# A change to a kernel

A Trainium2 kernel in raw Bass. Each change is traced through the code before it is run; then its result is given, and at the end why.

## The inputs

From the reference program:

~~~python
D_MODEL = 1024
BATCH = 1
SEQ = 2048
DEPTH = 2
N_A_LAYERS = DEPTH // 2
N_B_LAYERS = DEPTH - N_A_LAYERS
CONV_WIDTH = 3
N_HEADS = 8
HEAD_DIM = 64
ATT_WIDTH = N_HEADS * HEAD_DIM
Q_BLOCK = 128
RMS_EPS = 1e-6
DEPTH_2 = 1
D_MIX = 1024
POOL_WINDOWS = (2, 4, 8, 16)
POOL_WIDTH = 512
POOL_GROUP = POOL_WIDTH // len(POOL_WINDOWS)
N_KV_HEADS = 2
ATTN_WIDTH = N_HEADS * HEAD_DIM
KV_WIDTH = N_KV_HEADS * HEAD_DIM
N_IDX_HEADS = 8
IDX_DIM = 64
TOPK_MAX = 256
ROPE_THETA = 10000.0
EPS = 1e-6
SPLITS = (POOL_WIDTH, POOL_WIDTH, ATTN_WIDTH, KV_WIDTH, KV_WIDTH, ATTN_WIDTH,
          N_IDX_HEADS * IDX_DIM, IDX_DIM, N_IDX_HEADS)
D_IN_PROJ = 2888
_drawn_inputs = setup_inputs
def setup_inputs(seed=0):
    out = dict(first_inputs(seed))
    for name, value in second_inputs(seed + 1).items():
        if name != "x":
            out[name + "_2"] = value
    return out
def setup_inputs(seed=0):
    import zlib
    import numpy as np
    out = dict(_drawn_inputs(seed))
    spreads = {}
    factors = {'norm_kv': 6.591, 'norm_b': 6.823, 'b_ada_2': 5.373, 'q_norm_w_2': 8.0, 'k_norm_w_2': 8.0}
    for name, (base, spread) in spreads.items():
        noise = np.random.default_rng([zlib.crc32(name.encode()), seed]).standard_normal(out[name].shape)
        drawn = base * np.exp(spread * noise) if base else spread * noise
        out[name] = __import__('jax').numpy.asarray(drawn.astype(out[name].dtype))
    for name, factor in factors.items():
        out[name] = (out[name] * factor).astype(out[name].dtype)
    return out
~~~

## The kernel

This version passes the check below. Parts that the changes do not touch are left out, as marked.

~~~python
import math
import concourse.bass as bass
import numpy as np
from concourse import mybir
from collections import namedtuple
from contextlib import ExitStack, contextmanager
F32 = mybir.dt.float32
F32R = mybir.dt.float32r
ALU = mybir.AluOpType
ACT = mybir.ActivationFunctionType
P = 128
SEQ, DM = 2048, 1024
TILES = SEQ // P
KC = DM // P
NT = SEQ // 512
# ... lines 16 to 19 left out
    def sb(self, name, shape, dt=F32):
        return self.ctx.enter_context(self.nc.sbuf_tensor("s_" + name, shape, dt, side=self.side))
    def ps(self, name, shape, dt=F32):
# ... lines 23 to 26 left out
PART = HALF_SEQ // 2
# ... lines 28 to 46 left out
def load_pair(eng, raw, landed, w_in_a, g):
# ... lines 48 to 50 left out
    for slot, of in ((M.A11_B11, one[0]), (M.A21, two[0]), (M.A22_T4, two[1]), (M.A12_B21, one[1])):
        eng.dma_start(raw[:, slot], of).then_inc(landed, 16)
def phase_mixer(nc, sem, x, norm_a, w_in_a, conv_a, w_out_a, ident, xt_hi, xt_lo, early_raw, late_raw, x_late, y_t, y_out, space, landed, split, next_product, acc, pt, rows):
# ... lines 54 to 64 left out
    with ExitStack() as ctx:
        al = Alloc(nc, ctx)
# ... lines 67 to 84 left out
        first = al.sb("mx_first", [P, PART])
# ... lines 86 to 94 left out
        ps = [*(of[:].rearrange("p (a n) -> p a n", a=2) for of in acc), *(of[:].rearrange("p a k n -> p a (k n)") for of in pt)]
        x_in = [sem(f"nx_x_in{j}") for j in range(2)]
        norm_in, ready = sem("nx_norm_in"), sem("nx_ready")
        squared, rooted, inverted, normed = sem("nx_squared"), sem("nx_rooted"), sem("nx_inverted"), sem("nx_normed")
        transposed, taken, made = sem("nx_transposed"), sem("nx_taken"), sem("nx_made")
        early_hi, early_lo = sem("nx_early_hi"), sem("nx_early_lo")
        row_in, col_in, row_squared, row_rooted, row_inverted, row_normed = (sem("mx_row_" + of) for of in ("in", "col_in", "squared", "rooted", "inverted", "normed"))
# ... lines 102 to 104 left out
        cw_in, summed, hi_done, lo_done, product = sem("mx_cw_in"), sem("mx_summed"), sem("mx_hi_done"), sem("mx_lo_done"), sem("mx_product")
# ... lines 106 to 131 left out
        def _(sp):
# ... lines 133 to 157 left out
            def load_next(part):
                sp.wait_ge(lo_done, MULTS * (END + part))
                sp.dma_start(raw[part][:].rearrange("p (c a) k n -> p c (a k n)", a=2),
                             w_out_a.rearrange("(h c p) n -> h p c n", h=2, p=P)[part]).then_inc(w_in[part], 16)
# ... lines 162 to 209 left out
        def _(act):
            nc.scalar.preload_act_table(ACT.Sqrt)
            act.wait_ge(ready, 3)
            def square(i):
                j = i % 2
                act.wait_ge(x_in[j], 32 * (i // 2 + 1))
                for s in range(2):
# ... lines 217 to 219 left out
                    nc.scalar.activation(xn[:, j, s], xin[:, j, s], ACT.Square, accum_out=ss[:, j, s:s + 1]).then_inc(squared, 1)
                    act.wait_ge(squared, 2 * i + s + 1)
                    nc.scalar.activation(root[:, j, s:s + 1], ss[:, j, s:s + 1], ACT.Sqrt, bias=eps, scale=1.0 / DM).then_inc(rooted, 1)
# ... lines 223 to 243 left out
            def split_hi(g, m):
                if m in (M.A11_B11, M.A12_B21, M.A22_T4):
                    act.wait_ge(w_in[g % 2], 64 * (g // 2 + 1))
                else:
                    act.wait_ge(summed, 4 * g + (1, 2, 3, 4)[(M.S1_T1, M.S2_T2, M.S3_T3, M.S4_B22).index(m)])
# ... lines 249 to 263 left out
            def keep_first(g):
# ... lines 265 to 267 left out
                nc.scalar.activation(first[:], bank_of(ps, g, M.A11_B11), ACT.Copy).then_inc(first_kept, 1)
# ... lines 269 to 313 left out
        def _(dve):
            def norm(i):
                j = i % 2
                for s in range(2):
                    dve.wait_ge(rooted, 2 * i + s + 1)
# ... lines 319 to 321 left out
            def factors(w, done, before, b12):
                nc.vector.tensor_tensor(w[:, M.S1_T1], b12, w[:, M.A11_B11], ALU.subtract).then_inc(done, 1)
                nc.vector.tensor_tensor(w[:, M.S3_T3], w[:, M.S4_B22], b12, ALU.subtract).then_inc(done, 1)
                dve.wait_ge(done, before + 2)
                nc.vector.tensor_tensor(w[:, M.S2_T2], w[:, M.S4_B22], w[:, M.S1_T1], ALU.subtract).then_inc(done, 1)
                dve.wait_ge(done, before + 3)
# ... lines 328 to 353 left out
            def add_up(g, n):
# ... lines 355 to 358 left out
                if n == 1:
                    dve.wait_ge(summed, 4 * g + 1)
# ... lines 361 to 363 left out
                if n == 3:
                    dve.wait_ge(summed, 4 * g + 2)
                    ins = nc.vector.tensor_tensor(w[:, M.S4_B22], w[:, M.A12_B21], w[:, M.S2_T2], ALU.subtract)
                ins.then_inc(summed, 1)
# ... lines 368 to 379 left out
            def combine(g, m):
# ... lines 381 to 384 left out
                if m == M.S2_T2:
                    dve.wait_ge(first_kept, g + 1)
                    nc.vector.tensor_tensor(u2[:], b, first[:], ALU.add).then_inc(u2_made, 1)
# ... lines 388 to 390 left out
                if m == M.A12_B21:
                    nc.vector.tensor_tensor(upper[:, 0:PART], b, first[:], ALU.add).then_inc(c11_left, 1)
# ... lines 393 to 541 left out
    def at(name, offset, slot, shape, dt=F32):
# ... lines 543 to 545 left out
def make_factors(nc, dve, slot, done, before, b12):
# ... lines 547 to 549 left out
    dve.wait_ge(done, before + 2)
    nc.vector.tensor_tensor(slot(M.S2_T2), slot(M.S4_B22), slot(M.S1_T1), ALU.subtract).then_inc(done, 1)
    dve.wait_ge(done, before + 3)
    nc.vector.tensor_tensor(slot(M.A22_T4), slot(M.S2_T2), slot(M.A12_B21), ALU.subtract).then_inc(done, 1)
class ProjectSpace:
    MOD = 3 * DM // 2
    STEPS = 2 * KC
    AHEAD_BLOCKS = ((slice(0, 3), slice(3, KH)), (slice(0, KH),))
    def __init__(self, nc, sem, at_hi):
        KB = 1024
        S, UNIT = 8 * KB, P // 2
        hi, lo, rest = (at_hi + n * MULTS * S for n in range(3))
        block = [P, KH, PART]
        def at(name, offset, shape, dt=F32):
# ... lines 564 to 568 left out
        self.first, self.u2 = (at(of, hi + 3 * S + (4 + 2 * n) * KB, [P, PART]) for n, of in enumerate(("first", "u2")))
# ... lines 570 to 581 left out
        self.scale, self.c_col, self.ones, self.oa_small = small[:, 0:2 * KC], small[:, 2 * KC:3 * KC], small[:, 3 * KC:3 * KC + 1], small[:, 3 * KC + 1:]
        self.w_in, self.norms_in = [sem(f"pb_w_in{j}") for j in range(2)], sem("pb_norms_in")
        self.scaled, self.summed, self.w_hi_done, self.w_lo_done = sem("pb_scaled"), sem("pb_summed"), sem("pb_w_hi"), sem("pb_w_lo")
# ... lines 585 to 599 left out
    def scale_weights(self, nc, act, g, half):
        M = Strassen
        act.wait_ge(self.w_in[g % 2], 64 * (g // 2 + 1))
        act.wait_ge(self.norms_in, 32)
        first, last = ((M.A11_B11, M.A21), (M.A12_B21, M.A22_T4))[half]
# ... lines 605 to 608 left out
    def add_up(self, nc, dve, g, n):
# ... lines 610 to 614 left out
        if n == 1:
            dve.wait_ge(self.summed, 4 * g + 1)
# ... lines 617 to 619 left out
        if n == 3:
            dve.wait_ge(self.summed, 4 * g + 2)
            ins = nc.vector.tensor_tensor(w[:, M.S4_B22], w[:, M.A12_B21], w[:, M.S2_T2], ALU.subtract)
        ins.then_inc(self.summed, 1)
    def split_hi(self, nc, act, g, m):
        act.wait_ge(self.summed, 4 * (g + 1))
# ... lines 626 to 669 left out
def out_a_programs(nc, sem, x, y_t, y_stored, ident, space, landed, split, product, acc, pt, x1, h_late, proj, weights, norms, c_in, w_ada, b_ada, mod_kept):
# ... lines 671 to 681 left out
    added, squared, rooted = sem("oa_added"), sem("oa_squared"), sem("oa_rooted")
# ... lines 683 to 691 left out
    def sync(sp):
# ... lines 693 to 704 left out
        for n in range(TILES):
# ... lines 706 to 718 left out
            if n == 9:
# ... lines 720 to 723 left out
                with nc.allow_non_contiguous_dma(reason="a norm's weight, once"):
                    for which, norm in enumerate(norms):
                        sp.dma_start(proj.scale[:, which * KC:which * KC + KC], norm.rearrange("(k p) -> p k", p=P)).then_inc(proj.norms_in, 16)
# ... lines 727 to 731 left out
    def gpsimd(pool):
        nc.gpsimd.memset(eps, EPS).then_inc(ready, 1)
        nc.gpsimd.memset(proj.ones, 1.0).then_inc(proj.mod_ready, 1)
# ... lines 735 to 737 left out
    def scalar(act):
# ... lines 739 to 746 left out
        def stats(n):
# ... lines 748 to 752 left out
            nc.scalar.activation(xn[:, j], xin[:, j], ACT.Square, accum_out=ss[:, j:j + 1]).then_inc(squared, 1)
            act.wait_ge(squared, n + 1)
            nc.scalar.activation(root[:, j:j + 1], ss[:, j:j + 1], ACT.Sqrt, bias=eps, scale=1.0 / DM).then_inc(rooted, 1)
# ... lines 756 to 798 left out
    def vector(dve):
# ... lines 800 to 808 left out
        def norm(n):
            j = n % DEEP
            dve.wait_ge(rooted, n + 1)
# ... lines 812 to 880 left out
def project_programs(nc, sem, proj, acc, pt, weights, h_late, out_t, mod_kept, mod_row, next_space):
# ... lines 882 to 892 left out
    first, u2, u3, upper, lower, mod, ones, MOD = proj.first, proj.u2, proj.u3, proj.upper, proj.lower, proj.mod, proj.ones, proj.MOD
    u4 = upper[:, PART:]
    sums, turned = ([of[:].rearrange(f"{dims} -> p a ({inner})", a=2) for of in banks] for banks, dims, inner in ((acc, "p (a n)", "n"), (pt, "p a k n", "k n")))
    ps = [sums[0], turned[0], sums[1], turned[1]]
# ... lines 897 to 970 left out
    def scalar(act):
# ... lines 972 to 981 left out
        def keep_first(g):
# ... lines 983 to 985 left out
            nc.scalar.activation(first[:], bank_of(ps, g, M.A11_B11), ACT.Copy).then_inc(first_kept, 1)
# ... lines 987 to 1020 left out
    def vector(dve):
# ... lines 1022 to 1029 left out
        def combine(g, m):
# ... lines 1031 to 1034 left out
            if m == M.S2_T2:
                dve.wait_ge(first_kept, g + 1)
                nc.vector.tensor_tensor(u2[:], b, first[:], ALU.add).then_inc(u2_made, 1)
# ... lines 1038 to 1042 left out
            if m == M.A12_B21:
                nc.vector.tensor_tensor(upper[:, 0:PART], b, first[:], ALU.add).then_inc(c11_left, 1)
# ... lines 1045 to 1133 left out
class SecondOutSpace:
    AC = 4
    DEEP = 4
    EARLY = 2
    def __init__(self, nc, sem, right):
        at, KB, AC, D = nc.alloc_sbuf_tensor_at, 1024, self.AC, self.DEEP
# ... lines 1140 to 1143 left out
        base = nc.sbuf_base + 2 * KC * SEQ * 4
# ... lines 1145 to 1149 left out
        self.norms, self.norms_s = (at("s_pr_" + of, [P, 2], F32, offset=base + 44 * KB + 256 + n * 32) for n, of in enumerate(("norms", "norms_s")))
# ... lines 1151 to 1158 left out
        self.cols_in, self.norms_in, self.scale_made = sem("ob_cols_in"), sem("pr_norms_in"), sem("ob_scale_made")
# ... lines 1160 to 1183 left out
HD = 64
HEADS = 8
CHUNK = 512
class FirstHeads:
    def __init__(self, nc, sem, base):
# ... lines 1189 to 1203 left out
    def load_first(self, sp, kvqg_t, stored, product, before):
# ... lines 1205 to 1207 left out
        sp.wait_ge(product, before + M.S2_T2 + 1)
# ... lines 1209 to 1216 left out
    def split_first_high(self, nc, act, product, before):
        act.wait_ge(product, before)
# ... lines 1219 to 1230 left out
def phase_stick(nc, sem, kvqg_t, o_t, ident, loaded, space, w_out_b, x1, mod_row, norm_w, head_norms):
# ... lines 1232 to 1267 left out
    with ExitStack() as ctx:
        al = Alloc(nc, ctx)
# ... lines 1270 to 1300 left out
        def _(sp):
# ... lines 1302 to 1321 left out
            with nc.allow_non_contiguous_dma(reason="a few values of each channel, once"):
                for n, of in enumerate((mod_row[DM:2 * DM], norm_w, mod_row[0:DM])):
                    sp.dma_start(space.cols[:, n], of.rearrange("(k p) -> p k", p=P)).then_inc(space.cols_in, 16)
                for n, of in enumerate(head_norms):
                    w = of.rearrange("(p a) -> p a", a=1)
                    for at in range(0, P, 32):
                        half = at % HD
                        sp.dma_start(space.norms[at:at + 32, n:n + 1], w[half:half + 32]).then_inc(space.norms_in, 16)
                        sp.dma_start(space.norms_s[at:at + 32, n:n + 1], w[half ^ 32:(half ^ 32) + 32]).then_inc(space.norms_in, 16)
# ... lines 1331 to 1360 left out
        def _(act):
            def split(n, pair, piece):
                j, cols = pair % 2, piece_cols(piece)
                if n == 0:
                    return
                if pair >= 2:
                    act.wait_ge(z_ready, 2 * EACH * (pair - 1))
                act.wait_ge(k_in[piece], 16 * (pair + 1))
                nc.scalar.activation(k_hi[:, j, cols], k_raw[:, cols], ACT.Copy).then_inc(kh_done, 1)
                act.wait_ge(q_in[piece], 16 * (pair + 1))
                nc.scalar.activation(q_hi[:, j, cols], q_raw[:, cols], ACT.Copy).then_inc(qh_done, 1)
# ... lines 1372 to 1414 left out
        def _(dve):
            dve.wait_ge(edge_set, 1)
            def split(n, pair, piece):
                j, cols = pair % 2, piece_cols(piece)
                if n:
                    dve.wait_ge(kh_done, n + 1)
                    nc.vector.tensor_tensor(loaded.k_lo_of(pair)[:, cols], k_raw[:, cols], k_hi[:, j, cols].bitcast(F32), ALU.subtract).then_inc(kl_done, 1)
                    dve.wait_ge(qh_done, n + 1)
                    nc.vector.tensor_tensor(q_lo[:, j, cols], q_raw[:, cols], q_hi[:, j, cols].bitcast(F32), ALU.subtract).then_inc(ql_done, 1)
                dve.wait_ge(v_in[piece], 16 * (pair + 1))
                if pair:
                    dve.wait_ge(v_turned, n - PIECES + 1)
                nc.vector.tensor_tensor(v_step[:, cols], v_raw[:, j, cols], v_raw[:, j, 1 + cols.start:1 + cols.stop],
                                        ALU.subtract).then_inc(stepped, 1)
# ... lines 1429 to 1457 left out
            for t in range(-2, U + 2):
# ... lines 1459 to 1475 left out
                if t > -2:
                    for c in chores_at(t):
                        split(*c)
        @block.tensor
        def _(pe):
            def scores(u):
# ... lines 1482 to 1489 left out
                for m, (q, k) in enumerate(((q_high, k_high), (q_high, k_low), (q_low, k_high))):
                    for s in range(2):
                        rows_s = slice(s * HD, s * HD + HD)
# ... lines 1493 to 1517 left out
            def weigh(u):
# ... lines 1519 to 1524 left out
                for c in range(0, n, P):
                    for s in range(2):
                        rows_s = slice(s * HD, s * HD + HD)
# ... lines 1528 to 1540 left out
def phase_out_b(nc, sem, space, x1, o_t, kvqg_t, norm_f, ident, xf, xt_hi, xt_lo, xt_raw, next_w, next_ps):
    AC, D, EARLY = space.AC, space.DEEP, space.EARLY
    PIECE_TILES = 4
    with ExitStack() as ctx:
        al = Alloc(nc, ctx)
# ... lines 1546 to 1555 left out
        product, added, weighted, squared = sem("ob_product"), sem("ob_added"), sem("ob_weighted"), sem("ob_squared")
# ... lines 1557 to 1597 left out
        def _(act):
# ... lines 1599 to 1603 left out
            def squares(t):
# ... lines 1605 to 1608 left out
                nc.scalar.activation(junk[:], space.x_of(t), ACT.Square, accum_out=ss[:, j, 0:1]).then_inc(squared, 1)
                act.wait_ge(squared, 2 * t + 1)
                nc.scalar.activation(root[:, j, 0:1], ss[:, j, 0:1], ACT.Sqrt, bias=eps, scale=1.0 / DM).then_inc(rooted1, 1)
                act.wait_ge(weighted, t + 1)
                nc.scalar.activation(junk[:], y[:, j], ACT.Square, accum_out=ss[:, j, 1:2]).then_inc(squared, 1)
# ... lines 1614 to 1638 left out
        def _(dve):
# ... lines 1640 to 1648 left out
            def first_inverse(t):
# ... lines 1650 to 1653 left out
                dve.wait_ge(squared, 2 * t + 2)
                nc.vector.tensor_scalar(mean, ss[:, j, 1:2], r1[:, j:j + 1], 1.0 / DM, ALU.mult, ALU.mult).then_inc(averaged, 1)
            def norm(t):
# ... lines 1657 to 1669 left out
            for i in range(STEPS):
# ... lines 1671 to 1682 left out
                if 0 <= i - 1 < TILES:
                    first_inverse(i - 1)
                    norm(i - 1)
# ... lines 1686 to 1688 left out
        def _(pe):
# ... lines 1690 to 1715 left out
            for i in range(STEPS):
                if i < TILES:
                    multiply(i)
                if 0 <= i - TILES < NT - 1:
# ... lines 1720 to 1724 left out
HALO = max(WINDOWS)
# ... lines 1726 to 1728 left out
ROW_U, ROW_GP, ROW_Q, ROW_K, ROW_V, ROW_GA, ROW_QI, ROW_KI, ROW_WI = (int(r) for r in np.cumsum([0, 512, 512, 512, 128, 128, 512, 512, 64]))
# ... lines 1730 to 1734 left out
class AttentionSpace:
    def __init__(self, nc, sem):
        self.nc, self.sem = nc, sem
    def before_rotation(self, right):
        KB = 1024
        self.k_first = right.sb("sa_k_first", [P, 2, KV_HEADS, P], F32R)
        self.w_mix = self.nc.alloc_sbuf_tensor_at("s_pr_w_mix", [P, len(WINDOWS), P], F32, offset=self.nc.sbuf_top)
        self.pad = right.sb("sa_pad", [P, 32])
        self.ki_qi_q = right.sb("sa_ki_qi_q", [P, 4, SEQ], F32R)
        base = self.nc.sbuf_top
        self.ki_hi, self.ki_lo = self.ki_qi_q[:, 0], self.ki_qi_q[:, 1]
# ... lines 1746 to 1751 stand in the diff
        self.ki_in = [self.sem(f"sa_ki_in{n}") for n in range(len(KEY_PIECES["index"]))]
        self.q_in, self.qi_in = ([self.sem(f"sa_{of}_in{j}") for j in range(2)] for of in ("q", "qi"))
        self.rows_out, self.rows_stored = [self.sem(f"pr_out{j}") for j in range(2)], [0, 0]
        self.last_rows_out = self.sem("pr_last_out")
        self.wi_in, self.k_first_in = self.sem("sa_wi_in"), self.sem("sa_k_first_in")
    def before_selection(self, left):
        KB, at = 1024, self.nc.alloc_sbuf_tensor_at
# ... lines 1759 to 1762 left out
        self.out_w += [at(f"s_oc_w_arg{n}", [P, DM], F32R, offset=from_arg + (8 * n + 4) * KB) for n in range(6)]
        from_k, self.k_hi = place("sa_k_hi", [P, KV_HEADS, SEQ], F32R)
        self.k_lo = left.sb("sa_k_lo", [P, KV_HEADS, SEQ], F32R)
        self.out_w += [at(f"s_oc_w_k{n}", [P, DM], F32R, offset=from_k + (8 * n + 4) * KB) for n in range(4)]
        self.out_w_hi, self.out_w_lo = self.out_w[0:KC], self.out_w[KC:]
        of_low = [from_arg + (8 * n + 4) * KB for n in range(2, 6)] + [from_k + (8 * n + 4) * KB for n in range(4)]
# ... lines 1769 to 1771 left out
        self.out_m, self.out_g = (at(f"s_oc_{of}_raw", [P, 2, KC, P], F32, offset=from_score + (n + 1) * 8 * KB) for n, of in enumerate("mg"))
# ... lines 1773 to 1784 left out
def load_queries(sp, to, landed, b, first, rot_hi, rot_lo):
    for half, of in enumerate((rot_hi, rot_lo)):
        rows = of[first:first + 512, :].rearrange("(h d) (t n) -> t d h n", d=HD, n=P)
        sp.dma_start(to[half * HD:half * HD + HD, b % 2].bitcast(F32), rows[ORDER[b]]).then_inc(landed[b % 2], 16)
def load_keys(sp, space, kind, piece, rot_hi, rot_lo):
    cols = slice(*KEY_PIECES[kind][piece])
    of = [(ROT_KI, space.ki_hi, space.ki_lo)] if kind == "index" else [(ROT_K + HD * g, space.k_hi[:, g], space.k_lo[:, g]) for g in range(KV_HEADS)]
    landed = (space.ki_in if kind == "index" else space.k_in)[piece]
    for row, hi, lo in of:
        for half in range(2):
            rows = slice(half * HD, half * HD + HD)
            sp.dma_start(hi[rows, cols].bitcast(F32), rot_hi[row:row + HD, cols]).then_inc(landed, 16)
            sp.dma_start(lo[rows, cols].bitcast(F32), rot_lo[row:row + HD, cols]).then_inc(landed, 16)
def phase_project_rotate(nc, sem, w_in, xt_hi, xt_lo, w_pool, pool_scale, cos_t, sin_t, inv_count, p_t, mix_t, rot_hi, rot_lo, space, first, first_ps):
# ... lines 1799 to 1801 left out
    order = []
    for n in range(4):
        order += [("norm", ROW_Q + P * n, P, 0), ("plain", ROW_GP + P * n, P, None)]
    order += [("norm", ROW_K, P, 1), ("plain", ROW_V, P, None)]
    for n in range(4):
        order += [("pool", ROW_U + P * n, P, n), ("turn", ROW_QI + P * n, P, None)]
        order += [("plain", ROW_GA + P * n, P, None)] if n < 2 else []
    order += [("turn", ROW_KI, TAIL, None)] + [("plain", ROW_GA + P * n, P, None) for n in range(2, 4)]
    gates = [first + P * n for first in (ROW_GP, ROW_GA) for n in range(4)]
    assert sum(c for _, _, c, _ in order) == D_PROJ
    B = len(order)
    assert order[B - 1][0] == order[B - 2][0] == "plain" and order[B - 1][1] in gates
    posts = {b: n for n, b in enumerate(b for b in range(B) if order[b][0] != "plain")}
    norms_of = {b: n for n, b in enumerate(b for b in range(B) if order[b][0] == "norm")}
    pools_of = {b: n for n, b in enumerate(b for b in range(B) if order[b][0] == "pool")}
    turned_rows = {b: (HD if order[b][1] == ROW_KI else P) for b in posts if b not in pools_of}
    loads_of, at = {}, 0
    for b in turned_rows:
        at += turned_rows[b] // 32
        loads_of[b] = at
    def outputs(b):
        kind, first, cols, g = order[b]
        if kind == "pool":
            return [(stage[:, b % 2], mix_t[g * P:g * P + P, :])]
        if kind == "plain":
            return [(stage[:, b % 2], p_t[first:first + P, :])]
        to = {True: ROT_Q + first - ROW_Q, first >= ROW_K: ROT_K + first - ROW_K, first >= ROW_QI: ROT_QI + first - ROW_QI}[True]
        rows = turned_rows[b]
        rest = [(stage[rows:cols, b % 2], p_t[first + rows:first + cols, :])] if rows < cols else []
        return rest + [(rot[0:rows].bitcast(F32), rot_hi[to:to + rows, :]), (stage[0:rows, b % 2], rot_lo[to:to + rows, :])]
    outs_of, stored = {}, space.rows_stored
    turned_blocks = {b: n for n, b in enumerate(turned_rows)}
    with ExitStack() as ctx:
        al = Alloc(nc, ctx)
        raw, w_hi, w_lo = first.next_raw, first.next_hi, [first.next_lo, al.sb("pr_w_lo1", [P, KC, P], F32R)]
        stage = al.sb("pr_stage", [P, 2, SEQ])
        cos, sin, work, wide, w_mix = space.cos, space.sin, space.work, space.wide, space.w_mix
        rot = al.sb("pr_rot", [P, SEQ], F32R)
        al.sb("pr_kept", [P, (first.next_end - nc.sbuf_base) // 4])
        scale = al.sb("pr_scale", [P, WIDTHS])
# ... lines 1842 to 1853 stand in the diff
        for b in range(B - 1):
            stored[b % 2] += len(outputs(b))
            outs_of[b] = stored[b % 2]
        N_CONST = 16 * 5
        block = ctx.enter_context(nc.Block())
        def q_scale(b):
            return -HD ** -0.5 if order[b][1] < ROW_K else 1.0
        def wide_free(eng, b):
            before = [c for c in range(b) if c in norms_of or c in pools_of]
            if before and before[-1] in norms_of:
# ... lines 1864 to 1869 stand in the diff
                _, first, cols, _ = order[b]
                sp.wait_ge(lo_done, b)
                sp.dma_start(raw[:, :, 0:cols], w_in[:, first:first + cols].rearrange("(k p) n -> p k n", p=P)).then_inc(w_loaded, 16)
            def load_swapped(b):
                sp.wait_ge(left, b + 1)
                if posts[b]:
                    sp.wait_ge(posted, posts[b])
                for to in range(0, turned_rows[b], 32):
                    sp.dma_start(work[to:to + 32, :, 0:HALF],
                                 stage[to ^ 32:(to ^ 32) + 32, b % 2].rearrange("p (c n) -> p c n", c=2)).then_inc(xs_in, 16)
            load(1)
            sp.dma_start(cos[:], cos_t).then_inc(const_in, 16)
# ... lines 1882 to 1887 left out
            for b in range(B):
                if b and b + 2 < B:
                    load(b + 2)
                if b in turned_rows:
                    load_swapped(b)
            last_turned = max(turned_rows)
            sp.wait_ge(posted, posts[last_turned] + 1)
            sp.wait_ge(mixed, WIDTHS)
            for b in range(last_turned - 1, last_turned + 1):
                sp.wait_ge(out_done[b % 2], 16 * outs_of[b])
# ... lines 1898 to 1902 left out
            for g in range(KV_HEADS):
                for half in range(2):
                    for n, of in enumerate((rot_hi, rot_lo)):
                        sp.dma_start(space.k_first[half * HD:half * HD + HD, n, g].bitcast(F32), of[ROT_K + HD * g:ROT_K + HD * g + HD, 0:P]).then_inc(space.k_first_in, 16)
            load_queries(sp, space.qi_two, space.qi_in, FIRST_SELECTING + 1, ROT_QI, rot_hi, rot_lo)
            load_queries(sp, space.q_two, space.q_in, 1, ROT_Q, rot_hi, rot_lo)
            (src, dst), = outputs(B - 1)
            sp.wait_ge(left, B - 1 + NT)
            sp.dma_start(dst, src).then_inc(space.last_rows_out, 16)
# ... lines 1912 to 1921 stand in the diff
                elif b in posts:
                    pool.wait_ge(rot_lo_done, turned_blocks[b] + 1)
                pool.wait_ge(left, b + 1)
                for src, dst in outputs(b):
                    nc.gpsimd.dma_start(dst, src).then_inc(out_done[b % 2], 16)
        @block.scalar
        def _(act):
            nc.scalar.preload_act_table(ACT.Sqrt)
            def split(b):
                cols = order[b][2]
                act.wait_ge(w_loaded, 16 * (b + 1))
                if b >= 2:
                    act.wait_ge(product, b - 1)
                nc.scalar.activation(w_hi[b % 2][:, :, 0:cols], raw[:, :, 0:cols], ACT.Copy).then_inc(hi_done, 1)
            def leave(b):
                cols = order[b][2]
                act.wait_ge(product, b + 1)
                if b >= 2:
                    act.wait_ge(out_done[b % 2], 16 * outs_of[b - 2])
                gate = order[b][1] in gates
                nc.scalar.activation(stage[0:cols, b % 2], ps[b % 2][0:cols], ACT.Silu if gate else ACT.Copy).then_inc(left, 1)
                if b in norms_of:
# ... lines 1944 to 1949 stand in the diff
                    nc.scalar.activation(wide[:], ps[b % 2][:], ACT.Sqrt, bias=eps[:], scale=1.0 / HD).then_inc(rooted, 1)
                if b in pools_of:
                    g = order[b][3]
                    act.wait_ge(const_in, N_CONST)
                    act.wait_ge(mixed, pools_of[b] + 1)
                    nc.scalar.activation(stage[:, b % 2], ps[b % 2][:], ACT.Copy, scale=scale[:, g:g + 1]).then_inc(blended, 1)
# ... lines 1956 to 1966 stand in the diff
                if b:
                    leave(b - 1)
                if b + 1 < B:
                    split(b + 1)
                if b:
                    behind(b - 1)
            if B - 2 in turned_rows:
                take_high(B - 2)
            act.wait_ge(out_done[(B - 1) % 2], 16 * outs_of[B - 3])
            for t in range(NT):
                act.wait_ge(product, B + t)
                cols = slice(t * 512, t * 512 + 512)
                nc.scalar.activation(stage[:, (B - 1) % 2, cols], ps[(B - 1) % 2][:, cols], ACT.Silu).then_inc(left, 1)
        @block.vector
        def _(dve):
# ... lines 1982 to 1986 left out
            def split(b):
                cols = order[b][2]
                dve.wait_ge(hi_done, b + 1)
                nc.vector.tensor_tensor(w_lo[b % 2][:, :, 0:cols], raw[:, :, 0:cols], w_hi[b % 2][:, :, 0:cols].bitcast(F32), ALU.subtract).then_inc(lo_done, 1)
            def rotate(b):
                kind, _, _, norm = order[b]
                rows = turned_rows[b]
                def halves(t):
                    return t.rearrange("p (c n) -> p c n", c=2)
                a, s, r = halves(stage[0:rows, b % 2]), work[0:rows, :, 0:HALF], halves(wide[0:rows])
                c_v, s_v = halves(cos[0:rows]), halves(sin[0:rows])
                dve.wait_ge(left, b + 1)
                dve.wait_ge(xs_in, 16 * loads_of[b])
                if kind == "turn":
                    nc.vector.tensor_tensor(s, s, s_v, ALU.mult).then_inc(done, 1)
                    nc.vector.tensor_tensor(a, a, c_v, ALU.mult).then_inc(done, 1)
                    count[0] += 2
# ... lines 2004 to 2020 stand in the diff
                u = stage[:, b % 2]
                dve.wait_ge(left, b + 1)
                dve.wait_ge(posted, posts[b])
                wide_free(dve, b)
                for c in range(2):
# ... lines 2026 to 2038 left out
                    first = 0
                    if c == 0:
                        first = HALO
                        then(nc.vector.tensor_tensor(wide[:, 0:HALO], work[:, now, HALO:2 * HALO], inv[:, g], ALU.mult))
                        then(nc.vector.tensor_tensor(wide[:, 0:HALO], wide[:, 0:HALO], u[:, 0:HALO], ALU.subtract))
                    ins = nc.vector.scalar_tensor_tensor(wide[:, at + first:at + HALF], work[:, now, HALO + first:], 1.0 / w, u[:, at + first:at + HALF],
                                                         ALU.mult, ALU.subtract)
                    if c == 0:
                        then(ins)
                    else:
                        ins.then_inc(posted, 1)
            def take_low(b):
                rows, n = turned_rows[b], turned_blocks[b]
                low = stage[0:rows, b % 2]
# ... lines 2053 to 2064 stand in the diff
                    rotate(b - 1)
# ... lines 2066 to 2074 stand in the diff
                for t in range(NT):
                    ins = nc.tensor.matmul(ps[b % 2][:, t * 512:t * 512 + 512], w_mix[:, order[b][3], :], wide[:, t * 512:t * 512 + 512], start=True, stop=True)
                ins.then_inc(mixed, 1)
            for b in range(B):
                cols = order[b][2]
                pe.wait_ge(lo_done, b + 1)
                if b >= 2:
                    pe.wait_ge(left, b - 1)
                if b - 2 in norms_of:
                    pe.wait_ge(rooted, norms_of[b - 2] + 1)
                if b - 2 in pools_of:
                    pe.wait_ge(blended, pools_of[b - 2] + 1)
                if b == B - 1:
                    for t in range(NT):
                        for k in range(KC):
                            for m, (w, a) in enumerate(split_pass_list(w_hi, w_lo, xt_hi, xt_lo)):
                                ins = nc.tensor.matmul(ps[b % 2][:, t * 512:(t + 1) * 512], w[b % 2][:, k, :], a[:, k, t * 512:(t + 1) * 512],
                                                       start=(k == 0 and m == 0), stop=(k == KC - 1 and m == 2))
                        ins.then_inc(product, 1)
                    break
                for k in range(KC):
                    if k == KC - 1 and b - 1 in pools_of:
# ... lines 2097 to 2103 stand in the diff
                            ins = nc.tensor.matmul(ps[b % 2][0:cols, t * 512:(t + 1) * 512], w[b % 2][:, k, 0:cols], a[:, k, t * 512:(t + 1) * 512],
                                                   start=(k == 0 and m == 0), stop=(k == KC - 1 and m == 2))
                ins.then_inc(product, 1)
def normal_point(share):
    low, high = -8.0, 8.0
    for _ in range(60):
# ... lines 2110 to 2112 left out
def phase_select_attend(nc, sem, p_t, rot_hi, rot_lo, bit_int, bit_val, half_powers, rank_row, inverse_t, mix_t, ident, space, w_out):
    GROUP, WIDE = 512, 1024
    FAR = 1e30
    LOWEST = -3e38
# ... lines 2117 to 2130 left out
    P_DEEP, R_DEEP, DEEP, BANKS = 3, 3, 3, 5
# ... lines 2132 to 2236 left out
    with ExitStack() as ctx:
        al = Alloc(nc, ctx)
# ... lines 2239 to 2298 left out
        summed = al.sb("sa_summed", [1, 1])
# ... lines 2300 to 2306 left out
        sampled, meant, squared, sd_ready, guessed = sem("sa_sampled"), sem("sa_meant"), sem("sa_squared"), sem("sa_sd_ready"), sem("sa_guessed")
        moved_on = sem("sa_moved_on")
        counted, moved, signed, turned_up = sem("sa_counted"), sem("sa_moved"), sem("sa_signed"), sem("sa_turned_up")
# ... lines 2310 to 2321 left out
        def _(sp):
# ... lines 2323 to 2330 left out
            def bring_inverse(qb):
# ... lines 2332 to 2337 left out
                for side in range(2):
                    sp.dma_start(spread[side * HD:side * HD + HD], inverse_t.rearrange("(c s) q -> s c q", s=2)[side].partition_broadcast(HD)).then_inc(spread_in, 16)
# ... lines 2340 to 2370 left out
        def _(pool):
# ... lines 2372 to 2404 left out
            def start_search(b):
                i, j = place_of(b), b % 2
                pool.wait_ge(squared, i + 1)
# ... lines 2408 to 2456 left out
            def find_rank(b):
# ... lines 2458 to 2468 left out
                nc.gpsimd.tensor_copy(reported[:], summed[:]).then_inc(selected, 1)
# ... lines 2470 to 2502 left out
        def _(act):
# ... lines 2504 to 2537 left out
            def square(b):
# ... lines 2539 to 2542 left out
                nc.scalar.activation(junk_a[:, 0:n], score[:, b % AHEAD, 0:n], ACT.Square, bias=minus_mean[:], accum_out=squares[:]).then_inc(squared, 1)
                act.wait_ge(squared, i + 1)
# ... lines 2545 to 2579 left out
            nc.scalar.activation(w_idx[:], turn[turn_of["weights",] % 2][:, 0:TILES * IDX_HEADS].rearrange("p (t h) -> p t h", h=IDX_HEADS), ACT.Copy,
                                 scale=HD ** -0.5 * IDX_HEADS ** -0.5 * SMALL).then_inc(wi_left, 1)
# ... lines 2582 to 2621 left out
        def _(dve):
# ... lines 2623 to 2633 left out
            def mask(qb, h, m):
# ... lines 2635 to 2645 left out
                before = -LOWEST
                if m:
                    dve.wait_ge(masked, masks[qb, h, m - 1] + 1)
                    before = low_top[:, s % DEEP, side, m - 1:m]
                nc.vector.tensor_tensor_reduce(out=arg[:, s % DEEP, side, at:at + w], in0=pr[p % BANKS][:, 0:w], in1=bias[:, qb % 2, at:at + w], scale=1.0,
                                               scalar=before, op0=ALU.add, op1=ALU.min, accum_out=low_top[:, s % DEEP, side, m:m + 1]).then_inc(masked, 1)
# ... lines 2652 to 2715 left out
            def search(qb):
# ... lines 2717 to 2726 left out
                before = done[0]
                with dve.Fori(0, BITS) as i:
                    nc.vector.tensor_scalar(cand[:], pref[:], bit_i[:, bass.ds(i, 1)], flip[:, 0:1], ALU.bitwise_or, ALU.bitwise_xor).then_inc(searched, 1)
                    dve.wait_ge(searched, i * 4 + (before + 1))
                    nc.vector.tensor_scalar(ge, s, cand[:].bitcast(F32), None, ALU.is_ge, ALU.add, accum_out=tally[:, 0:1]).then_inc(searched, 1)
                    dve.wait_ge(searched, i * 4 + (before + 2))
                    nc.vector.tensor_scalar(kept[:], tally[:, 0:1], float(TOP), bit_f[:, bass.ds(i, 1)], ALU.is_ge, ALU.mult).then_inc(searched, 1)
                    dve.wait_ge(searched, i * 4 + (before + 3))
                    nc.vector.tensor_tensor(pref[:], pref[:], kept[:], ALU.bitwise_or).then_inc(searched, 1)
                    dve.wait_ge(searched, i * 4 + (before + 4))
# ... lines 2737 to 2830 left out
        def _(pe):
# ... lines 2832 to 2844 left out
            def scores(kind, qb, h, m):
# ... lines 2846 to 2857 left out
                if n >= BANKS:
                    was, b, head, part = products[n - BANKS]
                    if was == "index":
                        pe.wait_ge(relu_done, relus[b, head, part] + 1)
                    else:
                        pe.wait_ge(masked, masks[b, head, part] + 1)
# ... lines 2864 to 2922 left out
def phase_out_2(nc, sem, space, xf, mix_t, p_t, inverse_t, gate_row, out):
# ... lines 2924 to 2929 left out
    with ExitStack() as ctx:
        al = Alloc(nc, ctx)
# ... lines 2932 to 2951 left out
        def _(sp):
# ... lines 2953 to 2969 left out
            for side in range(2):
                sp.dma_start(space.spread[side * HD:side * HD + HD], inverse_t.rearrange("(c s) q -> s c q", s=2)[side].partition_broadcast(HD)).then_inc(spread_in, 16)
# ... lines 2972 to 3002 left out
        def _(dve):
            def split(t):
                j = t % DEEP
                dve.wait_ge(m_in[j], 48 * (t // DEEP))
                nc.vector.tensor_tensor(m_raw[:, j], m_raw[:, j], g_raw[:, j], ALU.mult).then_inc(gated, 1)
                dve.wait_ge(gated, t + 1)
                dve.wait_ge(m_hi_done, t + 1)
                nc.vector.tensor_tensor(lo_of[t % SPLIT], m_raw[:, j], hi_of[t % SPLIT].bitcast(F32), ALU.subtract).then_inc(m_lo_done, 1)
# ... lines 3011 to 3056 left out
def program(nc, a):
# ... lines 3058 to 3069 left out
        def sem(name):
            taken.append(nc.alloc_semaphore(name=name))
            return taken[-1]
# ... lines 3073 to 3076 left out
        al = Alloc(nc, ctx)
        return al.sb(name + "_hi", [P, KC, SEQ], F32R), al.sb(name + "_lo", [P, KC, SEQ], F32R)
    with ExitStack() as ctx, semaphores() as seam:
        ident = Alloc(nc, ctx).sb("ident", [P, P])
        first_heads = FirstHeads(nc, seam, nc.sbuf_base)
        with ExitStack() as first, semaphores() as sem:
# ... lines 3083 to 3090 left out
            split, product = [sem("oa_y_hi"), sem("oa_y_lo")], sem("oa_product")
# ... lines 3092 to 3096 left out
            out_a = out_a_programs(nc, sem, a["x"][0], y_t, (y_out, 16 * 2 * KC), ident, space, landed, split, product, acc, pt, x1, h_late, proj,
# ... lines 3098 to 3121 left out
def shape_constants():
# ... lines 3123 to 3125 left out
    cos, sin = np.cos(angle), np.sin(angle)
# ... lines 3127 to 3142 left out
~~~

## The check

Each version is built for the chip and then run in the instruction-level simulator with its race detector on. The run must end, and the outputs must be finite and agree with the reference within bounds. A version can fail by a data race, a semaphore race, a deadlock, NaN or inf, wrong values, a read of memory that it has not written, or a refusal by the build. The simulator fills memory that was never written with NaN and refuses most reads of bytes that still belong to an earlier tile.

## Change 1, to the kernel above

~~~diff
--- before.py
+++ after.py
@@ -1746,6 +1746,7 @@
         self.qi_two, self.q_two = (self.ki_qi_q[:, n].rearrange("p (j h n) -> p j h n", j=2, n=P) for n in (2, 3))
         self.cos, self.sin, self.wide = (self.nc.alloc_sbuf_tensor_at("s_pr_" + of, [P, SEQ], F32, offset=base + n * 8 * KB)
                                          for n, of in enumerate(("cos", "sin", "wide")))
+        self.wide_lo = self.nc.alloc_sbuf_tensor_at("s_pr_wide_lo", [P, SEQ], F32R, offset=base + 16 * KB)
         self.work = self.nc.alloc_sbuf_tensor_at("s_pr_work", [P, 2, HALO + SEQ // 2], F32, offset=base + 24 * KB)
         self.wi_raw = [self.nc.alloc_sbuf_tensor_at(f"s_sa_wi_raw{j}", [IDX_HEADS, SEQ // 2], F32, offset=base + n * KB) for j, n in enumerate((4, 12))]
         self.out_w = [self.nc.alloc_sbuf_tensor_at(f"s_oc_w_ki{n}", [P, DM], F32R, offset=base + n * 4 * KB) for n in range(6)]
@@ -1842,12 +1843,13 @@
         inv = al.sb("pr_inv", [P, WIDTHS, HALO])
         norms, norms_s = first.norms, first.norms_s
         eps = al.sb("pr_eps", [P, 1])
-        ones = al.sb("pr_ones", [P, P])
+        ones = al.sb("pr_ones", [P, P], F32R)
+        ones_f = wide[:, 0:P]
         ps = [first_ps, al.ps("pr_ps1", [P, SEQ])]
         w_loaded, hi_done, lo_done = first.next_in, first.next_hi_done, first.next_lo_done
         product, left = sem("pr_product"), sem("pr_left")
         const_in, ones_ready, done, xs_in = sem("pr_const_in"), sem("pr_ones_ready"), sem("pr_chain"), sem("pr_xs_in")
-        squared, summed, rooted = sem("pr_squared"), sem("pr_summed"), sem("pr_rooted")
+        squared, squares_hi, squares_lo, summed, rooted = (sem("pr_" + of) for of in ("squared", "squares_hi", "squares_lo", "summed", "rooted"))
         posted, mixed, blended = sem("pr_posted"), sem("pr_mixed"), sem("pr_blended")
         out_done = space.rows_out
         rot_hi_done, rot_lo_done = sem("pr_rot_hi"), sem("pr_rot_lo")
@@ -1864,6 +1866,10 @@
                 eng.wait_ge(posted, posts[before[-1]] + 1)
             elif before:
                 eng.wait_ge(mixed, pools_of[before[-1]] + 1)
+        def rot_free(eng, b):
+            if turned_blocks[b]:
+                before = list(turned_rows)[turned_blocks[b] - 1]
+                eng.wait_ge(out_done[before % 2], 16 * outs_of[before])
         @block.sync
         def _(sp):
             def load(b):
@@ -1912,10 +1918,10 @@
         @block.gpsimd
         def _(pool):
             nc.gpsimd.memset(eps[:], EPS).then_inc(ones_ready, 1)
-            nc.gpsimd.memset(ones[:], 0.0).then_inc(ones_ready, 1)
+            nc.gpsimd.memset(ones_f, 0.0).then_inc(ones_ready, 1)
             pool.wait_ge(ones_ready, 2)
             for h in range(2):
-                nc.gpsimd.memset(ones[h * HD:h * HD + HD, h * HD:h * HD + HD], 1.0).then_inc(ones_ready, 1)
+                nc.gpsimd.memset(ones_f[h * HD:h * HD + HD, h * HD:h * HD + HD], 1.0).then_inc(ones_ready, 1)
             for b in range(B - 1):
                 if b in pools_of:
                     pool.wait_ge(blended, pools_of[b] + 1)
@@ -1944,6 +1950,10 @@
                     wide_free(act, b)
                     act.wait_ge(left, b + 1)
                     nc.scalar.activation(wide[:], stage[:, b % 2], ACT.Square).then_inc(squared, 1)
+                    act.wait_ge(squared, norms_of[b] + 1)
+                    act.wait_ge(ones_ready, 5)
+                    rot_free(act, b)
+                    nc.scalar.activation(rot[:], wide[:], ACT.Copy).then_inc(squares_hi, 1)
             def behind(b):
                 if b in norms_of:
                     act.wait_ge(summed, norms_of[b] + 1)
@@ -1956,11 +1966,10 @@
             def take_high(b):
                 rows, n = turned_rows[b], turned_blocks[b]
                 act.wait_ge(posted, posts[b] + 1)
-                if n:
-                    before = list(turned_rows)[n - 1]
-                    act.wait_ge(out_done[before % 2], 16 * outs_of[before])
+                rot_free(act, b)
                 nc.scalar.activation(rot[0:rows], stage[0:rows, b % 2], ACT.Copy, scale=q_scale(b)).then_inc(rot_hi_done, 1)
             act.wait_ge(ones_ready, 4)
+            nc.scalar.activation(ones[:], ones_f, ACT.Copy).then_inc(ones_ready, 1)
             for b in range(B):
                 if b - 2 in turned_rows:
                     take_high(b - 2)
@@ -2004,17 +2013,23 @@
                     dve.wait_ge(done, count[0])
                     nc.vector.tensor_tensor(a, a, s, ALU.add).then_inc(posted, 1)
                     return
-                dve.wait_ge(first.norms_in, 16 * 16)
-                dve.wait_ge(squared, norms_of[b] + 1)
                 for c in range(2):
                     nc.vector.scalar_tensor_tensor(s[:, c], s[:, c], norms_s[:, norm:norm + 1], s_v[:, c], ALU.mult, ALU.mult).then_inc(done, 1)
-                    nc.vector.scalar_tensor_tensor(a[:, c], a[:, c], norms[:, norm:norm + 1], c_v[:, c], ALU.mult, ALU.mult).then_inc(done, 1)
                 dve.wait_ge(rooted, norms_of[b] + 1)
                 nc.vector.reciprocal(wide[:], wide[:]).then_inc(done, 1)
                 count[0] += 5
                 dve.wait_ge(done, count[0])
                 then(nc.vector.tensor_tensor(a, a, s, ALU.add))
                 nc.vector.tensor_tensor(a, a, r, ALU.mult).then_inc(posted, 1)
+            def turn_own(b):
+                norm = order[b][3]
+                a, c_v = (t.rearrange("p (c n) -> p c n", c=2) for t in (stage[:, b % 2], cos[:]))
+                dve.wait_ge(first.norms_in, 16 * 16)
+                dve.wait_ge(squared, norms_of[b] + 1)
+                for c in range(2):
+                    nc.vector.scalar_tensor_tensor(a[:, c], a[:, c], norms[:, norm:norm + 1], c_v[:, c], ALU.mult, ALU.mult).then_inc(done, 1)
+                dve.wait_ge(squares_hi, norms_of[b] + 1)
+                nc.vector.tensor_tensor(space.wide_lo[:], wide[:], rot[:].bitcast(F32), ALU.subtract).then_inc(squares_lo, 1)
             def pool(b):
                 g = order[b][3]
                 w = WINDOWS[g]
@@ -2053,12 +2068,14 @@
                 dve.wait_ge(rot_hi_done, n + 1)
                 nc.vector.scalar_tensor_tensor(low.bitcast(F32R), low, q_scale(b), rot[0:rows].bitcast(F32), ALU.mult, ALU.subtract).then_inc(rot_lo_done, 1)
             for b in range(B + 1):
-                if b + 1 < B:
-                    split(b + 1)
                 if b == 1:
                     dve.wait_ge(const_in, N_CONST)
                 if b - 2 in turned_rows:
                     take_low(b - 2)
+                if b - 1 in norms_of:
+                    turn_own(b - 1)
+                if b + 1 < B:
+                    split(b + 1)
                 if b - 1 in pools_of:
                     pool(b - 1)
                 elif b - 1 in posts:
@@ -2066,9 +2083,10 @@
         @block.tensor
         def _(pe):
             def sum_squares(b):
-                pe.wait_ge(squared, norms_of[b] + 1)
-                for t in range(NT):
-                    ins = nc.tensor.matmul(ps[b % 2][:, t * 512:t * 512 + 512], ones[:], wide[:, t * 512:t * 512 + 512], start=True, stop=True)
+                pe.wait_ge(squares_lo, norms_of[b] + 1)
+                for part, of in enumerate((rot, space.wide_lo)):
+                    for t in range(NT):
+                        ins = nc.tensor.matmul(ps[b % 2][:, t * 512:t * 512 + 512], ones[:], of[:, t * 512:t * 512 + 512], start=part == 0, stop=part == 1)
                 ins.then_inc(summed, 1)
             def pool_mix(b):
                 pe.wait_ge(posted, posts[b] + 1)
@@ -2097,7 +2115,7 @@
                         pool_mix(b - 1)
                     if k == KC // 2 and b - 1 in norms_of:
                         if b == 1:
-                            pe.wait_ge(ones_ready, 4)
+                            pe.wait_ge(ones_ready, 5)
                         sum_squares(b - 1)
                     for m, (w, a) in enumerate(split_pass_list(w_hi, w_lo, xt_hi, xt_lo)):
                         for t in range(NT - 1 if b == 0 else 0, NT):
~~~

### Trace

1. The diff, hunk by hunk.
 - `wide_lo` is placed at `base + 16 * KB`, F32R, [P, SEQ].
 - `ones` becomes F32R and `ones_f = wide[:, 0:P]`. Semaphores `squares_hi` and `squares_lo` are added.
 - `rot_free` is factored out of `take_high`.
 - The gpsimd memsets go to `ones_f`.
 - After Square, the scalar queue adds a copy of `wide` to `rot`.
 - `take_high` calls `rot_free`, and a copy `ones_f` to `ones` makes `ones_ready` 5.
 - `rotate` loses two waits and its writes of `a`. New `turn_own` holds them, and makes `wide_lo`.
 - The vector loop puts `take_low`, `turn_own`, then `split(b + 1)`.
 - `sum_squares` runs two accumulating passes, over `rot` and `wide_lo`. The `ones_ready` wait is 5.

2. Placement. `cos`, `sin`, `wide` sit at `base + n * 8 * KB`, so `wide` covers base+16 KB to base+24 KB and `work` starts at base+24 KB. Does `wide_lo` collide with `wide`? It covers exactly the same 8 KiB. The subtraction `space.wide_lo[:], wide[:], rot[:]` is therefore in place, with each output address equal to its own input address. The Trainium skill's warning on partly overlapping operands concerns shifted addresses in the two-port mode; here there are two tensor inputs and no shift. After it, `wide` is next written by the Sqrt, behind `summed`, which follows the PE reads. The alias holds up.

3. `ones`. Pool increments `ones_ready` to 2, then to 4. The scalar queue waits for 4, copies `ones_f` to `ones` and reaches 5. The Square of block 0 overwrites `wide` later on that same queue, after `leave(0)`. Any doubt about the overlap of copy and Square is met by `act.wait_ge(left, b + 1)` before the Square: the activation that raises `left` to 1 is issued on that queue after the copy. PE waits for 5 at b == 1. The matmul operands `ones`, `rot`, `wide_lo` are all F32R and were written as F32R. Nothing is mismatched there.

4. `rot` and the PSUM group. For block 0, `rot_free` waits on nothing, since `turned_blocks[0]` is 0. For block 2 it waits `16 * outs_of[0]`, the stores of block 0's `rot` and `stage`. `take_high(0)` rewrites `rot` only after `posted`, which follows `rooted`, which follows `summed`. `sum_squares` starts each 512-column bank at part 0 and stops it at part 1, and no other group opens in those banks between them. Each is ordered by a printed wait.

5. The chain count. Old `rotate` made 4 `done` increments plus the reciprocal, with `count[0] += 5`. Now `turn_own` makes 2, `rotate` makes 2 plus 1. Between them only `split(b + 1)` runs, and it increments `lo_done`. For block 0 the wait is at 5 and 5 increments exist. The count agrees.

6. Writers of `stage` in `turn_own`. Its lines are `dve.wait_ge(first.norms_in, 16 * 16)`, `dve.wait_ge(squared, norms_of[b] + 1)`, then `scalar_tensor_tensor(a[:, c], a[:, c], ...)` with `a` taken from `stage[:, b % 2]`. In the old code these writes stood in `rotate`, after `dve.wait_ge(left, b + 1)` and `dve.wait_ge(xs_in, 16 * loads_of[b])`. Those two waits remain in `rotate`, which now runs afterwards. `left` is implied by `squared`, because the Square waits for it. Is `xs_in` implied by anything?

7. The reader: `load_swapped(b)` waits `left >= b + 1` and, when `posts[b]` is not 0, `posted`. It then issues four DMAs from `stage[to ^ 32:(to ^ 32) + 32, b % 2]` into `work`, each adding 16 to `xs_in`. These read exactly the slot that `turn_own(b)` overwrites in place.

8. Block 0 by hand. `order[0]` is ("norm", ROW_Q, 128, 0), so `posts[0]` = 0, `loads_of[0]` = 4 and slot 0 is used. On SP, `if b and b + 2 < B` skips the load at b = 0, and `load_swapped(0)` goes out once `left` reaches 1. On the vector queue, iteration b = 1 waits `const_in`, skips `take_low`, and enters `turn_own(0)`: it waits `norms_in` 256 and `squared` 1. `squared` reaches 1 from a scalar instruction that itself follows `left`. So DMA reads of `stage[:, 0]` and vector writes of `stage[:, 0]` both hang from `left == 1`, on separate branches. `const_in` counts other DMAs, issued before these. The wait `xs_in >= 64` comes only in `rotate(0)`, after the writes. No printed line orders the pair.

9. Could a left-out line order it? Within `turn_own` every line is printed, and so are the vector loop and the scalar lines before `squared`. The omitted SP lines precede the loop and cannot make the vector queue wait for DMAs issued later. The pair stays unordered on every schedule.

10. Block 2, a middle trip. SP does `load(4)`, which waits `lo_done` 4, that is `split(3)`. In vector iteration 3 the order is now `turn_own(2)`, then `split(3)`. `load_swapped(2)` stands after `load(4)` on SP, so it copies `stage` after multiplication by the norm weight and cosine. The swapped half is then wrong: a second fault, in values, for blocks 2, 4, 6 and 8.

11. Deadlock. `turn_own(2)` needs `squares_hi`, which needs `rot_free` and so block 0's stores, which need `take_low(0)` in iteration 2. That lies behind on the vector queue. `split(3)` needs `hi_done` 4, from scalar `split(3)` after `leave(2)`. PE block 3 needs `lo_done` 4's predecessor work only, `split(3)`, and it then waits `squares_lo` at mid-block. No cycle appears.

12. Weighing. The alias, the group flags, `ones` and the counts hold. The moved writes outrun the `xs_in` wait: at block 0 an in-place vector write meets unordered DMA reads, which a race detector should flag first, before the wrong values of block 2 reach an output. The forecast is a data race on `stage`.

Verdict before the run: it fails with a data race (chance of passing: 4 in 100).

### Result

The version failed with a data race.

~~~text
RaceCondition: Single-core race (core 0)
WRITE(s_pr_stage) without proper synchronization with prior op READ(s_pr_stage) that updates pr_xs_in to 16, but this WRITE only waited on pr_xs_in >= 0 since its last clear or decrement (32 increments before that are not counted). The prior op is SDMA packets on HWDGE queue of SP (qSPDynamicHW) engines 0,1,2,3,4,5,6,7,8,9,10,11,12,13,14,15 (#534 on engine 0).
Prior Instruction I-21861 :  SP DMACopy wait:S[pr_left]>=1 out=[dt.float32@s_pr_work_21839_set:[[2080, 32], [1040, 2], [1, 1024]]] in=[dt.float32@s_pr_stage_set+131072:[[4096, 32], [1024, 2], [1, 1024]]] queue=qSPDynamicHW mode=Copy oob_is_err=True cce_op=AluOpType.bypass single_packet=False ant_dge_precooked=False  update:S[pr_xs_in]+=16
Current Instruction I-22295 : DVE TensorScalarPtr wait:S[pr_squared]>=1 out=[dt.float32@s_pr_stage_set:[[4096, 128], [1, 1024]]] in=[dt.float32@s_pr_stage_set:[[4096, 128], [1, 1024]], dt.float32@s_pr_norms_11428_set:[[2, 128], [1, 1]], dt.float32@s_pr_cos_21835_set:[[2048, 128], [1, 1024]]] op0=AluOpType.mult reverse0=False op1=AluOpType.mult reverse1=False apply_transpose=False is_tensor_scalar_addr=False is_scalar_tensor_tensor=True is_tensor_tensor_scan=False negate_second_output=False  update:S[pr_chain]++1
~~~

## Trying a fix

Step 8 found it: I-21861 is block 0's first swapped load, I-22295 the first multiply in `turn_own(0)`, which waited on `pr_squared` 1 but no `pr_xs_in`. `turn_own` needs `rotate`'s `xs_in` wait before writing `a`; every norm block passes through that one place.

~~~diff
--- before.py
+++ after.py
@@ -2025,4 +2025,5 @@
                 norm = order[b][3]
                 a, c_v = (t.rearrange("p (c n) -> p c n", c=2) for t in (stage[:, b % 2], cos[:]))
+                dve.wait_ge(xs_in, 16 * loads_of[b])
                 dve.wait_ge(first.norms_in, 16 * 16)
                 dve.wait_ge(squared, norms_of[b] + 1)
~~~

All four swapped loads must now land before `a` is overwritten. The risk is a deadlock: `load_swapped(2)` follows `load(4)`, which needs `lo_done` 4. Steps 10 and 11 misplace its source: iteration 3 runs `split(4)`, while `split(3)` ran in iteration 2, ahead of `turn_own(2)`. So the new wait closes no cycle, and block 2's feared wrong values go too. The aliased `wide_lo` remains the main doubt. Chance of passing: 88 in 100.

The patched version passed the check.

The run bears out the added wait: the race is gone, and no deadlock or wrong value showed; the patched version was not run on a chip. The patch cures the fault. It gives up the overlap of the swapped loads with the multiplies and with the `wide_lo` subtraction queued behind them. The subtraction itself needs no `xs_in`. The forecast's `lo_done` count takes block 0's split from left-out lines.

## Why change 1 failed

An engine's write over bytes that earlier DMAs read must be ordered after those DMAs have finished reading, which their full completion count shows. The code and the message decide this. Before the change, `rotate` placed the multiplies of `a` behind its waits for `left` and `xs_in`.

A chip can be harmed too. The Trainium skill's architecture page calls unsynchronised concurrent access to the same memory a real hazard, and the swapped half could pick up already scaled values.

The trace in hindsight. The trace's forecast was right, and steps 6 to 8 decided it.

Step 10 is false where it says "In vector iteration 3 the order is now `turn_own(2)`, then `split(3)`", as the try's forecast found. `load(4)` therefore does not force `load_swapped(2)` behind `turn_own(2)`: in the failing version block 2 had the same unordered pair, not certain wrong values. Step 12 repeats the error.

Step 11, "from scalar `split(3)` after `leave(2)`", is false: it follows `leave(1)`. PE block 3 also waits for `left` 2, besides `lo_done` 4; no cycle comes of it. Step 1 says too much where `rotate` loses "its writes of `a`": it loses the two multiplies by `norms` and `cos`, and still writes `a` in the add and the last multiply. Step 3 puts the Square "after `leave(0)`"; it is inside `leave(0)`. Step 9's "The omitted SP lines precede the loop" is not wholly true: lines 1898 to 1902 come after the loop on SP. They follow the four DMAs of block 0 and cannot hold back `turn_own(0)`, so its conclusion stands.

The patched version's pass clears, in the simulator, the `wide_lo` alias, `ones` and the two-pass sum, which it keeps.

To carry over. When a write is moved to an earlier place, list the waits that preceded it and check that each order it needs still holds, by that wait or by one that implies it, as `squared` implies `left` here. Look above all for the completion count of DMAs that read the old contents.
